# A change to a kernel

A Trainium2 kernel in raw Bass. Each change is traced through the code before it is run; then its result is given, and at the end why.

## The inputs

From the reference program:

~~~python
D_MODEL = 1024
BATCH = 1
SEQ = 256
DEPTH = 2
N_A_LAYERS = DEPTH // 2
N_B_LAYERS = DEPTH - N_A_LAYERS
EPS = 1e-6
D_FF = 2816
FFN_RES = 0.5
HGRN_HEADS = 8
HGRN_EXPAND = 128
HGRN_F_DIM = HGRN_HEADS * HGRN_EXPAND
HGRN_V_HEAD = D_MODEL // HGRN_HEADS
HGRN_CHUNK = 64
HGRN_IN_DIM = 2 * HGRN_F_DIM + 2 * D_MODEL
DIFF_HEADS = 8
DIFF_HEAD_DIM = D_MODEL // (2 * DIFF_HEADS)
DIFF_V_DIM = 2 * DIFF_HEAD_DIM
DIFF_Q_DIM = 2 * DIFF_HEADS * DIFF_HEAD_DIM
DIFF_KV_DIM = 2 * DIFF_HEADS * DIFF_HEAD_DIM + DIFF_HEADS * DIFF_V_DIM
Q_BLOCK = 128
N_BUCKETS = 32
MAX_DISTANCE = 128
kernel_name = "yoco_hgrn2_diffattn_macaron"
_drawn_inputs = setup_inputs
def setup_inputs(seed: int = 0) -> dict:
    key = jax.random.key(seed)
    ks = jax.random.split(key, 16)
    f32 = jnp.float32
    def nrm(k, shape, fan_in):
        return jax.random.normal(k, shape, f32) * fan_in ** -0.5
    def gain(k, shape):
        return 1.0 + 0.02 * jax.random.normal(k, shape, f32)
    return {
        "x": jax.random.normal(ks[0], (BATCH, SEQ, D_MODEL), f32),
        "norm_w": gain(ks[1], (DEPTH, 3, D_MODEL)),
        "ffn_w_in": nrm(ks[2], (DEPTH, 2, D_MODEL, 2 * D_FF), D_MODEL),
        "ffn_w_out": nrm(ks[3], (DEPTH, 2, D_FF, D_MODEL), D_FF),
        "hgrn_w_in": nrm(ks[4], (N_A_LAYERS, D_MODEL, HGRN_IN_DIM), D_MODEL),
        "hgrn_lower_bounds": 0.1 * jax.random.normal(ks[5], (DEPTH, HGRN_F_DIM), f32),
        "hgrn_gnorm_w": gain(ks[6], (N_A_LAYERS, HGRN_V_HEAD)),
        "hgrn_w_out": nrm(ks[7], (N_A_LAYERS, D_MODEL, D_MODEL), D_MODEL),
        "kv_norm_w": gain(ks[8], (D_MODEL,)),
        "w_kv": nrm(ks[9], (D_MODEL, DIFF_KV_DIM), D_MODEL),
        "rel_bias": 0.5 * jax.random.normal(ks[10], (N_BUCKETS, DIFF_HEADS), f32),
        "diff_w_q": nrm(ks[11], (N_B_LAYERS, D_MODEL, DIFF_Q_DIM), D_MODEL),
        "diff_lambda": 0.1 * jax.random.normal(ks[12], (N_B_LAYERS, 4, DIFF_HEAD_DIM), f32),
        "diff_subln_w": gain(ks[13], (N_B_LAYERS, DIFF_V_DIM)),
        "diff_w_out": nrm(ks[14], (N_B_LAYERS, D_MODEL, D_MODEL), D_MODEL),
        "final_norm_w": gain(ks[15], (D_MODEL,)),
    }
def setup_inputs(seed=0):
    import zlib
    import numpy as np
    out = dict(_drawn_inputs(seed))
    spreads = {}
    factors = {'hgrn_lower_bounds': 6.85,
     'hgrn_gnorm_w': 4.164,
     'kv_norm_w': 4.4,
     'diff_subln_w': 5.939,
     'final_norm_w': 2.862}
    for name, (base, spread) in spreads.items():
        noise = np.random.default_rng([zlib.crc32(name.encode()), seed]).standard_normal(out[name].shape)
        drawn = base * np.exp(spread * noise) if base else spread * noise
        out[name] = __import__('jax').numpy.asarray(drawn.astype(out[name].dtype))
    for name, factor in factors.items():
        out[name] = (out[name] * factor).astype(out[name].dtype)
    return out
~~~

## The kernel

This version passes the check below. Parts that the changes do not touch are left out, as marked.

~~~python
import math
import concourse.bass as bass
import numpy as np
from concourse import mybir
from concourse.alu_op_type import AluOpType as ALU
F32 = mybir.dt.float32
F32R = mybir.dt.float32r
U32 = mybir.dt.uint32
ACT = mybir.ActivationFunctionType
AX_X = mybir.AxisListType.X
ds = bass.ds
P = 128
EPS = 1e-6
MASKED = -3.0e38
CHUNK = 64
N_BUCKETS = 32
MAX_DISTANCE = 128
RING = 4
LOTS = 8
def shape_constants(T):
    ident = np.eye(P, dtype=np.float32)
    m, c = np.arange(P)[:, None], np.arange(P)[None, :]
# ... lines 23 to 29 left out
    bucket = np.where(rel < exact, rel, np.minimum(large, N_BUCKETS - 1))
    onehot = (np.arange(N_BUCKETS)[:, None] == bucket[None, :]).astype(np.float32)
    return {"c_ident": ident, "c_causal": causal, "c_resets": np.ascontiguousarray(resets),
            "c_onehot": onehot}
def trunk(nc, x, norm_w, ffn_w_in, ffn_w_out, hgrn_w_in, hgrn_lower_bounds, hgrn_gnorm_w,
          hgrn_w_out, kv_norm_w, w_kv, rel_bias, diff_w_q, diff_lambda, diff_subln_w,
          diff_w_out, final_norm_w, c_ident, c_causal, c_resets, c_onehot, out):
    _, T, D = x.shape
    F = ffn_w_out.shape[2]
    H = rel_bias.shape[1]
    KD, KF, TB = D // P, F // P, T // P
    NP_IN = F // 256
    NP_OUT = D // 256
    HP = H // 2
    DH = diff_lambda.shape[2]
    LAMBDA_INIT = 0.8 - 0.6 * math.exp(-0.3 * 1)
    assert T == 256 and D == 1024 and KF == 22 and H == 8 and DH == 64
    WHOLE = [(0, 4), (4, 4)]
    QUARTERS = [(0, [(0, 3), (3, 3)]), (6, [(0, 3), (3, 2)]),
                (11, [(0, 3), (3, 3)]), (17, [(0, 3), (3, 2)])]
    FFN_SLABS = 2 * NP_IN + 4 * NP_OUT
    S_FFN1 = 0
    S_HGRN = S_FFN1 + FFN_SLABS
    S_HOUT = S_HGRN + 4 * HP
    S_FFN2 = S_HOUT + NP_OUT
    S_KV = S_FFN2 + FFN_SLABS
    S_FFN3 = S_KV + 8
    S_DIFF = S_FFN3 + FFN_SLABS
    S_DOUT = S_DIFF + 4
    S_FFN4 = S_DOUT + NP_OUT
    S_END = S_FFN4 + FFN_SLABS
    FFNS = [(S_FFN1, 0), (S_FFN2, 1), (S_FFN3, 2), (S_FFN4, 3)]
    W_NORM = {0: 0, 1: KD, 2: 2 * KD, 3: 3 * KD, 4: 4 * KD, 5: 5 * KD, 6: 7 * KD}
    W_KV = 6 * KD
    W_LB = 8 * KD
    W_GN = 10 * KD
    W_SUB = W_GN + 1
    NCOL = W_SUB + 1
    VECTORS = [(norm_w.rearrange("l s (c p) -> (l s c) p", p=P), 0),
# ... lines 69 to 72 left out
    at = [16512]
    def place(name, shape, dt, offset=None):
        size = 4 * int(np.prod(shape[1:]))
        where = at[0] if offset is None else offset
        if offset is None:
            at[0] += -(-size // 32) * 32
        return nc.alloc_sbuf_tensor_at(name, list(shape), dt, offset=where), where
# ... lines 80 to 109 left out
    AX_, AY_ = at_hhi + 4 * KD * T, at_hlo + 4 * KD * T
    B2 = 4 * 512
    def scratch(name, shape, offset):
        return place(name, shape, F32, offset)[0]
# ... lines 114 to 126 left out
    state = scratch("state", [P, 2, 3, P], at_w + 512 + 5 * B2)
    fr, fg, kk, lg, bc, dm, dl, e0 = (
        scratch(n, [P, 2, T], at_z + j * B2) for j, n in enumerate(("fr", "fg", "kk", "lg", "bc", "dm", "dl", "e0")))
    e1, e2, e3, qr, sg, qq = (
        scratch(n, [P, 2, T], AX_ + j * B2) for j, n in enumerate(("e1", "e2", "e3", "qr", "sg", "qq")))
    qi, ki, kd, qe = (scratch(n, [P, 2, T], AY_ + j * B2) for j, n in enumerate(("qi", "ki", "kd", "qe")))
    o_sb = scratch("o_sb", [P, TB, 2, P], AY_ + 4 * B2)
    o_sq = scratch("o_sq", [P, TB, 2, P], AY_ + 5 * B2)
    bias = scratch("bias", [P, H, T], at_z)
    q_T = scratch("q_T", [P, 2 * HP, T], at_z + 8192)
    NS = P + T
    sc = scratch("sc", [P, 2, 2, NS], AX_)
    pr = scratch("pr", [P, 2, NS], AX_ + 4 * 4 * NS)
    pa = scratch("pa", [P, NS], AX_ + 6 * 4 * NS)
    p_T = scratch("p_T", [P, 2, NS], AY_)
    y_rows = scratch("y_rows", [P, TB, D], at_z)
    y_w = scratch("y_w", [P, KD, T], at_w)
    banks = [nc.alloc_psum_tensor(f"bank{b}", [P, 512], F32) for b in range(8)]
    bias_dram = nc.dram_tensor("bias_scratch", [H, T + P], F32, kind="Internal")
    bias_wide = nc.dram_tensor("bias_wide", [P, H * (T + P)], F32, kind="Internal")
    def sem(name):
        return nc.alloc_semaphore(name)
    lot_landed = [sem(f"lot_landed{j}") for j in range(LOTS)]
    hi_split, lo_split, slab_used = sem("hi_split"), sem("lo_split"), sem("slab_used")
    x_landed = [sem(f"x_landed{j}") for j in range(2)]
    vec_landed = [sem("vec_landed_sp"), sem("vec_landed_act")]
    ident_landed, hg_landed = sem("ident_landed"), sem("hg_landed")
    tab_landed, lam_landed = sem("tab_landed"), sem("lam_landed")
    ones_set, neg_set, aT_zeroed, brow_set = sem("ones_set"), sem("neg_set"), sem("aT_zeroed"), sem("brow_set")
    x_turned, vec_turned, cols_ready = sem("x_turned"), sem("vec_turned"), sem("cols_ready")
    brow_done, brow_ready, bias_stored, bias_widened, bias_landed = (
        sem("brow_done"), sem("brow_ready"), sem("bias_stored"), sem("bias_widened"), sem("bias_landed"))
    lb_step, lb_exp, lam_dot, lam_exp, lam_step = (
        sem("lb_step"), sem("lb_exp"), sem("lam_dot"), sem("lam_exp"), sem("lam_step"))
    resid_act = sem("resid_act")
    even_done, half_ready, resid_ready = sem("even_done"), sem("half_ready"), sem("resid_ready")
    xh_ready, xl_ready, kxh_ready, kxl_ready = (
        sem("xh_ready"), sem("xl_ready"), sem("kxh_ready"), sem("kxl_ready"))
    sumsq_step, stat_done, ms_ready, rstd_ready, diag_ready, rb_done, rb_ready = (
        sem("sumsq_step"), sem("stat_done"), sem("ms_ready"), sem("rstd_ready"), sem("diag_ready"),
        sem("rb_done"), sem("rb_ready"))
    gate_scaled, silu_ready, hid_ready, hidh_ready, hidl_ready = (
        sem("gate_scaled"), sem("silu_ready"), sem("hid_ready"), sem("hidh_ready"), sem("hidl_ready"))
    fr_ready, fsig_ready, f_ready, lg_ready, bc_ready, d_ready, k_ready = (
        sem("fr_ready"), sem("fsig_ready"), sem("f_ready"), sem("lg_ready"), sem("bc_ready"), sem("d_ready"), sem("k_ready"))
    qr_ready, qsig_ready, q_ready = sem("qr_ready"), sem("qsig_ready"), sem("q_ready")
    e_ready, ki_ready, kqd_ready = sem("e_ready"), sem("ki_ready"), sem("kqd_ready")
    coreA_done, kdr_ready, aT_ready, coreB_done, st_ready = (
        sem("coreA_done"), sem("kdr_ready"), sem("aT_ready"), sem("coreB_done"), sem("st_ready"))
    hv_ready, gsig_ready, hgate_ready = sem("hv_ready"), sem("gsig_ready"), sem("hgate_ready")
    o_done, o_ready, osq_ready, oss_ready, oms_ready, ors_ready, on_step = (
        sem("o_done"), sem("o_ready"), sem("osq_ready"), sem("oss_ready"), sem("oms_ready"), sem("ors_ready"), sem("on_step"))
    oT_done, oh_ready, ol_ready = sem("oT_done"), sem("oh_ready"), sem("ol_ready")
    kv_ready, qT_ready = sem("kv_ready"), sem("qT_ready")
    sc_done, sc_ready, nmx_ready, exp_ready, rcp_ready, rl_ready, pa_ready, pr_ready, pT_done, pT_ready = (
        sem("sc_done"), sem("sc_ready"), sem("nmx_ready"), sem("exp_ready"), sem("rcp_ready"), sem("rl_ready"),
        sem("pa_ready"), sem("pr_ready"), sem("pT_done"), sem("pT_ready"))
    yw_ready, y_turned, y_ready, y_stored = sem("yw_ready"), sem("y_turned"), sem("y_ready"), sem("y_stored")
    def fh(pair):
        return 2 * (pair % 2), 2 * (pair % 2) + 1
    def u_of(head, c):
        j = (c // 2) * 2 + head
        return banks[6 + c % 2][:, j * P:(j + 1) * P]
    def out_bank(m, c):
        return ((0, 1, 2, 3, 5, 6, 4, 7), (0, 1, 2, 3, 4, 6, 5, 7))[m][c]
    def turn_bank(m):
        return banks[(7, 5)[m]]
    block = nc.Block()
    block.__enter__()
    @block.sync
    def _(sp):
        def lot(s, i, b, src):
            m = 2 * s + b
            kc = src.shape[1]
            if m >= LOTS:
                sp.wait_ge(lo_split, m - LOTS + 1 + 8 * i)
            sp.dma_start(raw[:, m % LOTS, 0:kc, :], src).then_inc(lot_landed[m % LOTS], 16)
        def slab(s, i, w, k_first, lots, col):
            for b, (k0, kc) in enumerate(lots):
                lot(s, i, b, w[:, k_first + k0:k_first + k0 + kc, ds(col, 256)])
        def ffn(base, l, j):
            win = ffn_w_in[l, j].rearrange("(k p) n -> p k n", p=P)
            wout = ffn_w_out[l, j].rearrange("(k p) n -> p k n", p=P)
            def pair(s, i, col):
                slab(s, i, win, 0, WHOLE, col)
                slab(s + 1, i, win, 0, WHOLE, col + F)
            start = 0
            if base == 0:
                pair(0, 0, 0)
                slab(2, 0, win, 0, WHOLE, 256)
                sp.dma_start(table[:], rel_bias).then_inc(tab_landed, 16)
                sp.dma_start(onehot[:], c_onehot).then_inc(tab_landed, 16)
                sp.dma_start(lam_rows[:], diff_lambda[0].partition_broadcast(P)).then_inc(lam_landed, 16)
                sp.dma_start(causal[:], c_causal).then_inc(hg_landed, 16)
                sp.dma_start(resets[:], c_resets).then_inc(hg_landed, 16)
                slab(3, 0, win, 0, WHOLE, 256 + F)
                start = 2
            loops = (NP_IN - start) // 2
            with sp.Fori(0, loops) as i:
                pair(base + 2 * start, i, i * 512 + start * 256)
                pair(base + 2 * start + 2, i, i * 512 + (start + 1) * 256)
            if start + 2 * loops < NP_IN:
                pair(base + 2 * NP_IN - 2, 0, (NP_IN - 1) * 256)
            with sp.Fori(0, NP_OUT) as i:
                for q, (k_first, lots) in enumerate(QUARTERS):
                    slab(base + 2 * NP_IN + q, i, wout, k_first, lots, i * 256)
# ... lines 233 to 244 left out
        for dp in range(NP_OUT):
            slab(S_HOUT + dp, 0, who, 0, WHOLE, dp * 256)
        ffn(S_FFN2, 0, 1)
        wkv = w_kv.rearrange("(k p) n -> p k n", p=P)
# ... lines 249 to 266 left out
    def _(pe):
        mm = nc.tensor.matmul
        def three(o, whi, wlo, xhi, xlo, first, last):
            mm(o, whi, xhi, start=first, stop=False)
            mm(o, whi, xlo, start=False, stop=False)
            return mm(o, wlo, xhi, start=False, stop=last)
        def split_wait(s, i, b):
            pe.wait_ge(lo_split, 2 * s + b + 1 + 8 * i)
        def features(s, i, lots, outs, ahi, alo, k_first=0, first=True, last=True, act=None, middle=None):
            for g in range(2):
                for b, (k0, kc) in enumerate(lots):
                    if g == 0:
                        split_wait(s, i, b)
                    for k in range(k0, k0 + kc):
                        if act is not None and g == 0:
                            pe.wait_ge(act[0], act[1](k_first + k))
                        final = last and k == lots[-1][0] + lots[-1][1] - 1
                        wc = slice(g * P, (g + 1) * P)
                        ins = three(outs[g], w_hi[:, s % RING, k, wc], w_lo[:, s % RING, k, wc],
                                    ahi[:, k_first + k, :], alo[:, k_first + k, :],
                                    first and k == 0, final)
                if g == 0 and middle is not None:
                    ins.then_inc(middle, 1)
            ins.then_inc(slab_used, 1)
# ... lines 291 to 302 left out
        def two(bank):
            return [bank[:, 0:T], bank[:, T:2 * T]]
        def stat(r):
            pe.wait_ge(sumsq_step, 15 * r)
            for tb in range(TB):
                ins = mm(banks[4][:, tb:tb + 1], sumsq[:, tb * P:(tb + 1) * P], ones[:, 0:1],
                         start=True, stop=True)
            ins.then_inc(stat_done, 1)
        def spread(r):
            pe.wait_ge(diag_ready, r + 1)
            mm(banks[5][:, 0:T], ones[:], diag[:], start=True, stop=True).then_inc(rb_done, 1)
        def x_chunk(r):
            return (xl_ready, lambda k: 8 * r + k + 1)
        def ffn(base, f, r_in, r_out, stats):
            def pair(s, i, p, act=None, mid=()):
                g_bank, u_bank = fh(p)
                if p >= 2 or not isinstance(i, int):
                    pe.wait_ge(gate_scaled, NP_IN * f + p - 1 + 2 * i)
                features(s, i, WHOLE, two(banks[g_bank]), x_hi, x_lo, act=act)
                if mid and r_in:
                    stat(r_in)
                elif mid:
                    pe.wait_ge(tab_landed, 32)
                    mm(banks[3][0:H, 0:T], table[:], onehot[:], start=True, stop=True).then_inc(brow_done, 1)
                if p >= 2 or not isinstance(i, int):
                    pe.wait_ge(hid_ready, NP_IN * f + p - 1 + 2 * i)
                features(s + 1, i, WHOLE, two(banks[u_bank]), x_hi, x_lo)
                if mid:
                    spread(r_in)
            pair(base, 0, 0, act=x_chunk(r_in), mid=stats)
            if r_in == 0:
                pe.wait_ge(brow_ready, 1)
            pair(base + 2, 0, 1)
            with pe.Fori(0, 4) as i:
                pair(base + 4, i, 2)
                pair(base + 6, i, 3)
            pair(base + 20, 0, 10)
            sb = base + 2 * NP_IN
            def out_pair(s, i, c, wait):
                if wait:
                    pe.wait_ge(resid_ready, 8 * r_out + c + 1 - 4 + 1 + 2 * i)
                b = [banks[4 + c % 4][:, 0:T], banks[4 + (c + 1) % 4][:, 0:T]]
                for q, (k_first, lots) in enumerate(QUARTERS):
                    pe.wait_ge(hidl_ready, NP_IN * f + (NP_IN if q == 3 else NP_IN - 1))
                    features(s + q, i, lots, b, h_hi, h_lo, k_first=k_first, first=q == 0,
                             last=q == 3, middle=even_done if q == 3 else None)
            out_pair(sb, 0, 0, False)
            out_pair(sb + 4, 0, 2, False)
            out_pair(sb + 8, 0, 4, True)
            out_pair(sb + 12, 0, 6, True)
        def out_part(base, m, dp, g, k0, k1):
            o = banks[out_bank(m, 2 * dp + g)][:, 0:T]
            for k in range(k0, k1):
                if g == 0 and k % 4 == 0:
                    split_wait(base + dp, 0, k // 4)
                if g == 0:
                    pe.wait_ge(ol_ready, HP * m + k // 2 + 1)
                wc = slice(g * P, (g + 1) * P)
                ring = (base + dp) % RING
                ins = three(o, w_hi[:, ring, k, wc], w_lo[:, ring, k, wc], h_hi[:, k, :], h_lo[:, k, :],
                            k == 0, k == KD - 1)
            if k1 == KD:
                ins.then_inc(slab_used if g else even_done, 1)
        def mixer_out(base, m):
            for dp in range(NP_OUT):
                for g in range(2):
                    out_part(base, m, dp, g, KD - 2 if dp < NP_OUT - 1 else 0, KD)
        def turn_out(m, p):
            pe.wait_ge(on_step, (2 * (p + 1) if m == 0 else 2 * HP + p + 1))
            for head in range(2):
                for tb in range(TB):
                    ins = nc.tensor.transpose(turn_bank(m)[:, head * T + tb * P:head * T + (tb + 1) * P],
                                              o_sb[:, tb, head, :], ident[:])
            ins.then_inc(oT_done, 1)
        pe.wait_ge(ident_landed, 16)
        for c in range(KD):
            if c == 2:
                for q in range(2):
                    pe.wait_ge(vec_landed[q], 16 * 3)
                nc.tensor.transpose(banks[0][:, 0:NCOL], vec_rows[0:NCOL, :], ident[0:NCOL, 0:NCOL]).then_inc(vec_turned, 1)
            if c % 4 == 0:
                pe.wait_ge(x_landed[c // 4], 16)
            for tb in range(TB):
                ins = nc.tensor.transpose(banks[4 + c // 2][:, (c % 2) * T + tb * P:(c % 2) * T + (tb + 1) * P],
                                          x_rows[:, tb, c * P:(c + 1) * P], ident[:])
            if c % 2:
                ins.then_inc(x_turned, 1)
        pe.wait_ge(ones_set, 1)
        pe.wait_ge(cols_ready, 1)
        ffn(S_FFN1, 0, 0, 1, True)
        def core_a(i, after=True):
            pe.wait_ge(kqd_ready, i + 1)
            pe.wait_ge(ki_ready, i + 1)
            if after:
                pe.wait_ge(o_ready, i)
            for tb in range(TB):
                for head in range(2):
                    nc.tensor.transpose(banks[4][:, (2 * tb + head) * P:(2 * tb + head + 1) * P],
                                        kd[:, head, tb * P:(tb + 1) * P], ident[:])
            for head in range(2):
                for tb in range(TB):
                    t = slice(tb * P, (tb + 1) * P)
                    ins = mm(banks[5][:, (2 * head + tb) * P:(2 * head + tb + 1) * P], ki[:, head, t],
                             qi[:, head, t], start=True, stop=True)
            ins.then_inc(coreA_done, 1)
        def core_b(i):
            pe.wait_ge(kdr_ready, i + 1)
            pe.wait_ge(hv_ready, i + 1)
            for head in range(2):
                for c in range(3):
                    tok = slice(CHUNK * (c % 2), CHUNK * (c % 2) + CHUNK)
                    ins = mm(u_of(head, c), kd_rows[tok, c // 2, head, :],
                             hv[tok, c // 2, head * P:(head + 1) * P], start=True, stop=True)
            ins.then_inc(coreB_done, 1)
        def core_c(i):
            pe.wait_ge(aT_ready, i + 1)
            pe.wait_ge(st_ready, 6 * (i + 1))
            for tb in range(TB):
                for head in range(2):
                    lo = (2 * tb + head) * P
                    ins = mm(banks[4][:, lo:lo + P], a_T[:, head, tb, :], hv[:, tb, head * P:(head + 1) * P],
                             start=True, stop=tb == 0)
                    for c in (2 * tb, 2 * tb + 1):
                        if c:
                            rows = slice(CHUNK * (c % 2), CHUNK * (c % 2) + CHUNK)
                            ins = mm(banks[4][rows, lo:lo + P], qe[:, head, c * CHUNK:(c + 1) * CHUNK],
                                     state[:, head, c - 1, :], start=False, stop=True, skip_group_check=tb == 0)
            ins.then_inc(o_done, 1)
        features(S_HGRN, 0, WHOLE, two(banks[0]), x_hi, x_lo, act=x_chunk(1))
        stat(1)
        features(S_HGRN + 1, 0, WHOLE, two(banks[1]), x_hi, x_lo)
        spread(1)
        tokens(S_HGRN + 2, 0, banks[2], x_hi, x_lo)
        tokens(S_HGRN + 3, 0, banks[3], x_hi, x_lo)
        pe.wait_ge(fr_ready, 1)
        features(S_HGRN + 4, 0, WHOLE, two(banks[0]), x_hi, x_lo)
        core_a(0, after=False)
        def head_pair(s, i, n, last):
            pe.wait_ge(qr_ready, i + n)
            features(s + 1, i, WHOLE, two(banks[1]), x_hi, x_lo)
            core_b(i + n - 1)
            tokens(s + 2, i, banks[2], x_hi, x_lo)
            core_c(i + n - 1)
            pe.wait_ge(hgate_ready, i + n)
            tokens(s + 3, i, banks[3], x_hi, x_lo)
            if not last:
                pe.wait_ge(fr_ready, i + n + 1)
                features(s + 4, i, WHOLE, two(banks[0]), x_hi, x_lo)
                turn_out(0, i + n - 1)
                core_a(i + n)
        with pe.Fori(0, HP - 2) as i:
            head_pair(S_HGRN + 4, i, 1, False)
        last = HP - 1
        head_pair(S_HGRN + 4 * last, 0, last, True)
        turn_out(0, last - 1)
        pe.wait_ge(qr_ready, HP)
        out_part(S_HOUT, 0, 0, 0, 0, KD - 2)
        core_a(last)
        out_part(S_HOUT, 0, 0, 1, 0, KD - 2)
        core_b(last)
        pe.wait_ge(hgate_ready, HP)
        out_part(S_HOUT, 0, 1, 0, 0, KD - 2)
        core_c(last)
        out_part(S_HOUT, 0, 1, 1, 0, KD - 2)
        for g in range(2):
            out_part(S_HOUT, 0, 2, g, 0, KD - 2)
        turn_out(0, last)
        mixer_out(S_HOUT, 0)
        ffn(S_FFN2, 1, 2, 3, True)
        for j in range(8):
            if j >= 4:
                pe.wait_ge(kv_ready, j - 3)
            if j < 4:
                features(S_KV + j, 0, WHOLE, two(banks[j % 4]), kx_hi, kx_lo,
                         act=(kxl_ready, lambda k: k + 1) if j == 0 else None)
            else:
                tokens(S_KV + j, 0, banks[j % 4], kx_hi, kx_lo)
            if j == 0:
                stat(3)
            if j == 1:
                spread(3)
        pe.wait_ge(kv_ready, 8)
        ffn(S_FFN3, 2, 3, 4, False)
        def scores(h):
            pe.wait_ge(qT_ready, 2 if h < 4 else 4)
            if h >= 2:
                pe.wait_ge(sc_ready, 4 * (h - 1))
            rows = slice(DH * (h % 2), DH * (h % 2) + DH)
            for m in range(2):
                bank = banks[2 * (h % 2) + m]
                n = m * HP + h // 2
                mm(bank[:, 0:P], q_T[rows, n, 0:P], k_T[rows, n, 0:P], start=True, stop=True)
                ins = mm(bank[:, P:NS], q_T[rows, n, P:T], k_T[rows, n, 0:T], start=True, stop=True)
            ins.then_inc(sc_done, 1)
        def turn_probs(h):
            pe.wait_ge(pr_ready, 2 * (h + 1))
            for j in range(3):
                ins = nc.tensor.transpose(banks[4][:, j * P:(j + 1) * P], pr[:, h % 2, j * P:(j + 1) * P], ident[:])
            ins.then_inc(pT_done, 1)
        def values(h):
# ... lines 503 to 511 left out
            if h % 2:
                ins.then_inc(o_done, 1)
        for j in range(4):
            features(S_DIFF + j, 0, WHOLE, two(banks[j]), x_hi, x_lo,
                     act=x_chunk(4) if j == 0 else None)
            if j == 0:
                stat(4)
# ... lines 519 to 532 left out
        for dp in range(NP_OUT - 1):
            for g in range(2):
                out_part(S_DOUT, 1, dp, g, 0, KD - 2)
        mixer_out(S_DOUT, 1)
        ffn(S_FFN4, 3, 5, 6, True)
# ... lines 538 to 545 left out
    def _(act):
        A = nc.scalar.activation
        def split(s, i, lots):
            for b, (k0, kc) in enumerate(lots):
                split_lot(2 * s + b, i, k0, kc)
        def split_lot(m, i, k0, kc):
            s = m // 2
            act.wait_ge(lot_landed[m % LOTS], 16 * (m // LOTS + 1) + 16 * i)
            if m % 2 == 0 and s >= RING:
                act.wait_ge(slab_used, s - RING + 1 + 4 * i)
            A(w_hi[:, s % RING, k0:k0 + kc, :], raw[:, m % LOTS, 0:kc, :], ACT.Copy).then_inc(hi_split, 1)
# ... lines 557 to 564 left out
        def ffn(base, f, r_out):
            def pair(s, i, p, lots_g=WHOLE, lots_u=WHOLE):
                split(s + 4, i, lots_g)
                act.wait_ge(gate_scaled, NP_IN * f + p + 1 + 2 * i)
                A(gate_s[:, p % 2, :], gate_s[:, p % 2, :], ACT.Silu).then_inc(silu_ready, 1)
                split(s + 5, i, lots_u)
                act.wait_ge(hid_ready, NP_IN * f + p + 1 + 2 * i)
                A(h_hi[:, ds(2 * p + 4 * i, 2), :], gate_s[:, p % 2, :].rearrange("p (c t) -> p c t", c=2),
                  ACT.Copy).then_inc(hidh_ready, 1)
            pair(base, 0, 0)
            with act.Fori(0, 4) as i:
                pair(base + 2, i, 1)
                pair(base + 4, i, 2)
            pair(base + 18, 0, 9, QUARTERS[0][1], QUARTERS[1][1])
            pair(base + 20, 0, 10, QUARTERS[2][1], QUARTERS[3][1])
            sb = base + 2 * NP_IN
            def out_pair(s, i, dp, lots4):
                for q in range(3):
                    if lots4[q]:
                        split(s + 4 + q, i, lots4[q])
                for g in range(2):
                    if r_out < 6:
                        x_high(r_out, 2 * dp + g, i, 2)
                if lots4[3]:
                    split(s + 7, i, lots4[3])
            with act.Fori(0, NP_OUT - 1) as i:
                out_pair(sb, i, 0, [q[1] for q in QUARTERS])
            nxt = sb + 4 * NP_OUT
            out_pair(nxt - 4, 0, NP_OUT - 1, [WHOLE if nxt + q < S_END else None for q in range(4)])
        def mixer_out(base, r_out):
            for c in range(KD):
                x_high(r_out, c)
                if c == KD - 3:
                    split(base + RING, 0, WHOLE)
            for q in range(1, RING):
                split(base + RING + q, 0, WHOLE)
        def o_square(n):
            act.wait_ge(o_ready, n)
            A(o_sq[:], o_sb[:], ACT.Square).then_inc(osq_ready, 1)
        def o_high(m, n, p, w):
            act.wait_ge(oT_done, n)
            A(h_hi[:, ds(2 * p, 2), :], turn_bank(m)[:].rearrange("p (c t) -> p c t", c=2), ACT.Copy,
              scale=w).then_inc(oh_ready, 1)
        def x_first(c):
            A(x_hi[:, c, :], resid[:, c, :], ACT.Copy,
              scale=cols[:, c + W_NORM[0]:c + W_NORM[0] + 1]).then_inc(xh_ready, 1)
# ... lines 611 to 629 left out
        act.wait_ge(resid_ready, 8)
        x_first(4)
        x_first(5)
        split_lot(1, 0, 4, 4)
        resid_chunks(3)
        split(1, 0, WHOLE)
        for tb in range(TB):
            ins = A(x_rows[:, tb, :], x_rows[:, tb, :], ACT.Square, accum_out=m_sq[:, tb:tb + 1])
        ins.then_inc(stat_done, 1)
        for s in range(2, 4):
            split(s, 0, WHOLE)
        act.wait_ge(lb_step, 2)
        A(lb_tmp[:, 2:4, :], lb_tmp[:, 0:2, :], ACT.Exp).then_inc(lb_exp, 1)
        act.wait_ge(lam_dot, 1)
        A(lam4[:, 2:4], lam4[:, 0:2], ACT.Exp).then_inc(lam_exp, 1)
        act.wait_ge(brow_ready, 1)
        act.wait_ge(brow_set, 1)
        act.dma_start(bias_dram[:, :], bias_rows[:]).then_inc(bias_stored, 16)
        ffn(S_FFN1, 0, 1)
        act.wait_ge(bias_stored, 16)
        act.dma_start(bias_wide[:, :], bias_dram.ap().rearrange("h r -> (h r)").partition_broadcast(P)
                      ).then_inc(bias_widened, 16)
        def head_pair(s, i, prev, first):
            n = i + (0 if first else prev + 1)
            split(s + 4, i, WHOLE)
            act.wait_ge(fr_ready, n + 1)
            A(fg[:], fr[:], ACT.Sigmoid).then_inc(fsig_ready, 1)
            split(s + 5, i, WHOLE)
            act.wait_ge(qr_ready, n + 1)
            A(sg[:], qr[:], ACT.Sigmoid).then_inc(qsig_ready, 1)
            act.wait_ge(f_ready, n + 1)
            A(lg[:], fg[:], ACT.Ln).then_inc(lg_ready, 1)
            act.wait_ge(d_ready, n + 1)
            A(e2[:], dm[:], ACT.Exp, scale=-1.0).then_inc(e_ready, 1)
            A(e3[:], dl[:], ACT.Exp).then_inc(e_ready, 1)
            A(e1[:], dm[:], ACT.Exp).then_inc(e_ready, 1)
            A(e0[:], bc[:], ACT.Exp).then_inc(e_ready, 1)
            split(s + 6, i, WHOLE)
            if not first:
                o_square(i + prev + 1)
            split(s + 7, i, WHOLE)
            act.wait_ge(slab_used, s + 4 + 4 * i)
            if not first:
                act.wait_ge(on_step, 2 * (i + prev + 1))
            for tb in range(TB):
                ins = A(hgate[:, tb, :], banks[3][:, tb * 256:(tb + 1) * 256], ACT.Sigmoid, scale=r_col[:, tb:tb + 1])
            ins.then_inc(gsig_ready, 1)
            if not first:
                o_high(0, i + prev + 1, i + prev, cols[:, W_GN:W_GN + 1])
        head_pair(S_HGRN, 0, -1, True)
        with act.Fori(0, HP - 1) as i:
            head_pair(S_HGRN + 4, i, 0, False)
        o_square(HP)
        o_high(0, HP, HP - 1, cols[:, W_GN:W_GN + 1])
        mixer_out(S_HOUT, 2)
        ffn(S_FFN2, 1, 3)
        for j in range(8):
            split(S_KV + j + 4, 0, WHOLE)
        ffn(S_FFN3, 2, 4)
        act.wait_ge(bias_widened, 16)
        act.dma_start(bias[:], bass.AP(bias_wide, P - 1, [[H * (T + P) - 1, P], [T + P, H], [1, T]])
                      ).then_inc(bias_landed, 16)
        def exps(h):
            act.wait_ge(nmx_ready, h + 1)
            if h >= 1:
                act.wait_ge(rcp_ready, h)
            for m in range(2):
                for blk, (a, b) in enumerate(((0, P), (P, NS))):
                    j = 2 * m + blk
                    ins = A(sc[:, h % 2, m, a:b], sc[:, h % 2, m, a:b], ACT.Exp, bias=neg_mx[:, j:j + 1],
                            accum_out=p_sum[:, j:j + 1])
            ins.then_inc(exp_ready, 1)
        for j in range(3):
            split(S_DIFF + j + 4, 0, WHOLE)
        exps(0)
        split(S_DIFF + 7, 0, WHOLE)
        for h in range(H):
# ... lines 707 to 710 left out
            if h % 2:
                act.wait_ge(o_done, HP + h // 2 + 1)
                if h >= 3:
                    act.wait_ge(oT_done, HP + h // 2)
# ... lines 715 to 725 left out
    def _(dve):
        V = nc.vector
        def split(s, i, lots):
            for b, (k0, kc) in enumerate(lots):
                split_lot(2 * s + b, i, k0, kc)
        def split_lot(m, i, k0, kc):
            s = m // 2
            dve.wait_ge(hi_split, m + 1 + 8 * i)
            V.tensor_tensor(w_lo[:, s % RING, k0:k0 + kc, :], raw[:, m % LOTS, 0:kc, :],
                            w_hi[:, s % RING, k0:k0 + kc, :].bitcast(F32), ALU.subtract).then_inc(lo_split, 1)
# ... lines 736 to 744 left out
        def bcast(ap):
            return ap[:].unsqueeze(1).to_broadcast([P, 2, T])
        def pair_ap(ap):
            return ap.rearrange("p (c t) -> p c t", c=2)
        def ms(r):
            dve.wait_ge(stat_done, r + 1)
            V.tensor_scalar(m_sq, banks[4][:, 0:2] if r else m_sq, 1.0 / D, EPS, ALU.mult, ALU.add).then_inc(ms_ready, 1)
        def diagonal(r):
            dve.wait_ge(rstd_ready, r + 1)
            for tb in range(TB):
                ins = V.tensor_scalar(diag[:, tb * P:(tb + 1) * P], ident[:], r_col[:, tb:tb + 1], None, ALU.mult)
            ins.then_inc(diag_ready, 1)
        def rb_copy(r):
            dve.wait_ge(rb_done, r + 1)
            V.tensor_copy(rstd_b[:], banks[5][:, 0:T]).then_inc(rb_ready, 1)
        def ffn(base, f, r_in, r_out, stats, n_rb):
            def pair(s, i, p, lots_g=WHOLE, lots_u=WHOLE, first=False):
                if first and stats:
                    if r_in:
                        ms(r_in)
                    split(s + 4, i, lots_g)
                    if r_in:
                        diagonal(r_in)
                    rb_copy(r_in)
                    dve.wait_ge(rb_ready, n_rb)
                dve.wait_ge(slab_used, s + 1 + 4 * i)
                g_bank, u_bank = fh(p)
                V.tensor_tensor(pair_ap(gate_s[:, p % 2, :]), pair_ap(banks[g_bank][:]), bcast(rstd_b),
                                ALU.mult).then_inc(gate_scaled, 1)
                if not (first and stats):
                    split(s + 4, i, lots_g)
                dve.wait_ge(slab_used, s + 2 + 4 * i)
                dve.wait_ge(silu_ready, NP_IN * f + p + 1 + 2 * i)
                V.tensor_tensor(gate_s[:, p % 2, :], gate_s[:, p % 2, :], banks[u_bank][:],
                                ALU.mult).then_inc(hid_ready, 1)
                split(s + 5, i, lots_u)
                dve.wait_ge(hidh_ready, NP_IN * f + p + 1 + 2 * i)
                hh = h_hi[:, ds(2 * p + 4 * i, 2), :]
                V.tensor_tensor(h_lo[:, ds(2 * p + 4 * i, 2), :], pair_ap(gate_s[:, p % 2, :]), hh.bitcast(F32),
                                ALU.subtract).then_inc(hidl_ready, 1)
            pair(base, 0, 0, first=True)
            with dve.Fori(0, 4) as i:
                pair(base + 2, i, 1)
                pair(base + 4, i, 2)
            pair(base + 18, 0, 9, QUARTERS[0][1], QUARTERS[1][1])
            pair(base + 20, 0, 10, QUARTERS[2][1], QUARTERS[3][1])
            sb = base + 2 * NP_IN
            def chunk(s, c, g, done):
                done()
                V.scalar_tensor_tensor(half_out[:, g, :], banks[4 + c % 4][:, 0:T], 0.5, rstd_b[:], ALU.mult,
                                       ALU.mult).then_inc(half_ready, 1)
                dve.wait_ge(half_ready, 8 * f + c + 1)
                V.tensor_tensor(resid[:, c, :], resid[:, c, :], half_out[:, g, :], ALU.add).then_inc(resid_ready, 1)
                if r_out < 6:
                    x_low(r_out, c)
                else:
                    dve.wait_ge(resid_ready, 8 * r_out + c + 1)
                    V.tensor_scalar(y_w[:, c, :], resid[:, c, :], cols[:, W_NORM[6] + c:W_NORM[6] + c + 1], None,
                                    ALU.mult).then_inc(yw_ready, 1)
            for dp in range(NP_OUT):
                s = sb + 4 * dp
                nxt = [(q, s + 4 + q, QUARTERS[q][1] if dp < NP_OUT - 1 else WHOLE) for q in range(4)]
                for q, ns, lots in nxt[:3]:
                    if ns < S_END:
                        split(ns, 0, lots)
                chunk(s, 2 * dp, 0, lambda: dve.wait_ge(even_done, NP_OUT * (r_out - 1) + dp + 1))
                chunk(s, 2 * dp + 1, 1, lambda: dve.wait_ge(slab_used, s + 4))
                if nxt[3][1] < S_END:
                    split(nxt[3][1], 0, nxt[3][2])
        def mixer_out(base, m, r_out):
            for c in range(KD):
# ... lines 816 to 819 left out
                V.tensor_tensor(resid[:, c, :], resid[:, c, :], banks[out_bank(m, c)][:, 0:T], ALU.add).then_inc(resid_ready, 1)
                if c not in (0, KD - 2):
                    x_low(r_out, c - 1)
                if c == KD - 3:
# ... lines 824 to 828 left out
        def o_norm(n, gated):
            dve.wait_ge(osq_ready, n)
            V.tensor_reduce(o_ss.rearrange("p (b h) -> p b h", b=TB), o_sq[:], AX_X, ALU.add).then_inc(oss_ready, 1)
            dve.wait_ge(oss_ready, n)
            V.tensor_scalar(o_ms, o_ss, 1.0 / P, EPS, ALU.mult, ALU.add).then_inc(oms_ready, 1)
        def o_scale(n, gated, n_step):
            dve.wait_ge(ors_ready, n)
            rs = o_rs.unsqueeze(2).to_broadcast([P, 4, P])
            flat = o_sb[:].rearrange("p b h e -> p (b h) e")
            V.tensor_tensor(flat, flat, rs, ALU.mult).then_inc(on_step, 1)
            if gated:
                dve.wait_ge(on_step, n_step - 1)
                V.tensor_tensor(o_sb[:].rearrange("p b h e -> p b (h e)"), o_sb[:].rearrange("p b h e -> p b (h e)"),
                                hgate[:], ALU.mult).then_inc(on_step, 1)
        def o_low(m, n, p, w):
            dve.wait_ge(oh_ready, n)
            V.scalar_tensor_tensor(h_lo[:, ds(2 * p, 2), :], pair_ap(turn_bank(m)[:]), w,
                                   h_hi[:, ds(2 * p, 2), :].bitcast(F32), ALU.mult, ALU.subtract).then_inc(ol_ready, 1)
        def resid_chunks(j):
            dve.wait_ge(x_turned, j + 1)
            for c in (2 * j, 2 * j + 1):
                V.tensor_copy(resid[:, c, :], banks[4 + j][:, (c % 2) * T:(c % 2 + 1) * T]).then_inc(resid_ready, 2)
# ... lines 851 to 891 left out
        dve.wait_ge(lam_step, 1)
        V.tensor_scalar(neg_lam, neg_lam, -LAMBDA_INIT, None, ALU.add).then_inc(lam_step, 1)
        V.tensor_scalar(sub_w, cols[:, W_SUB:W_SUB + 1], 1.0 - LAMBDA_INIT, None, ALU.mult).then_inc(lam_step, 1)
        ffn(S_FFN1, 0, 0, 1, True, 1)
        dve.wait_ge(hg_landed, 32)
# ... lines 897 to 899 left out
        def by_chunk(ap):
            return ap[:].rearrange("p h (c j) -> p (h c) j", j=CHUNK)
        def a_evac(n):
            dve.wait_ge(coreA_done, n + 1)
            V.tensor_copy(kd_rows[:].rearrange("p b h e -> p (b h e)"), banks[4][:]).then_inc(kdr_ready, 1)
            V.copy_predicated(a_T[:].rearrange("p h b e -> p (h b) e"),
                              causal[:].bitcast(U32).unsqueeze(1).to_broadcast([P, 4, P]),
                              banks[5][:].rearrange("p (j e) -> p j e", j=4)).then_inc(aT_ready, 1)
        def b_evac(n):
# ... lines 909 to 911 left out
            for c in (1, 2):
                for head in range(2):
                    dve.wait_ge(st_ready, 6 * n + 2 * c + head - 1)
                    V.scalar_tensor_tensor(state[:, head, c, :], state[:, head, c - 1, :],
                                           e0[:, head, c * CHUNK + CHUNK - 1:c * CHUNK + CHUNK],
                                           u_of(head, c), ALU.mult, ALU.add).then_inc(st_ready, 1)
        def c_evac(n):
            dve.wait_ge(o_done, n + 1)
            V.tensor_copy(o_sb[:].rearrange("p b h e -> p (b h e)"), banks[4][:]).then_inc(o_ready, 1)
        def head_pair(s, i, prev, first):
            n = i + (0 if first else prev + 1)
            pv = None if first else i + prev
            if first:
                ms(1)
                split(s + 4, i, WHOLE)
                diagonal(1)
                rb_copy(1)
                dve.wait_ge(rb_ready, 2)
            dve.wait_ge(slab_used, s + 1 + 4 * i)
            V.tensor_tensor(fr[:], pair_ap(banks[0][:]), bcast(rstd_b), ALU.mult).then_inc(fr_ready, 1)
            if not first:
                split(s + 4, i, WHOLE)
                a_evac(pv)
            dve.wait_ge(slab_used, s + 2 + 4 * i)
            V.tensor_tensor(qr[:], pair_ap(banks[1][:]), bcast(rstd_b), ALU.mult).then_inc(qr_ready, 1)
            split(s + 5, i, WHOLE)
            if not first:
                b_evac(pv)
            dve.wait_ge(fsig_ready, n + 1)
            for head in range(2):
                hc = 2 * n + head
                ins = V.tensor_scalar(fg[:, head, :], fg[:, head, :], small[:, ds(hc + 16, 1)], small[:, ds(hc + 8, 1)],
                                      ALU.mult, ALU.add)
            ins.then_inc(f_ready, 1)
            dve.wait_ge(f_ready, n + 1)
            V.tensor_scalar(kk[:], fg[:], -1.0, 1.0, ALU.mult, ALU.add).then_inc(k_ready, 1)
            dve.wait_ge(lg_ready, n + 1)
            V.tensor_tensor_scan(bc[:].rearrange("p h t -> p (h t)"), resets[:], lg[:].rearrange("p h t -> p (h t)"),
                                 0.0, ALU.mult, ALU.add).then_inc(bc_ready, 1)
            dve.wait_ge(bc_ready, n + 1)
            b3 = by_chunk(bc)
            V.tensor_tensor(by_chunk(dm), b3, b3[:, :, CHUNK // 2 - 1:CHUNK // 2].to_broadcast([P, 8, CHUNK]), ALU.subtract)
            V.tensor_tensor(by_chunk(dl), b3[:, :, CHUNK - 1:CHUNK].to_broadcast([P, 8, CHUNK]), b3, ALU.subtract).then_inc(d_ready, 1)
            split(s + 6, i, WHOLE)
            if not first:
                c_evac(pv)
            dve.wait_ge(slab_used, s + 3 + 4 * i)
            for tb in range(TB):
                ins = V.tensor_scalar(hv[:, tb, :], banks[2][:, tb * 256:(tb + 1) * 256], r_col[:, tb:tb + 1], None, ALU.mult)
            ins.then_inc(hv_ready, 1)
            if not first:
                o_norm(pv + 1, True)
            dve.wait_ge(e_ready, 4 * n + 1)
            dve.wait_ge(k_ready, n + 1)
            V.tensor_tensor(ki[:], kk[:], e2[:], ALU.mult).then_inc(ki_ready, 1)
            if not first:
                o_scale(pv + 1, True, 2 * (pv + 1))
            split(s + 7, i, WHOLE)
            dve.wait_ge(gsig_ready, n + 1)
            for tb in range(TB):
                ins = V.scalar_tensor_tensor(hgate[:, tb, :], banks[3][:, tb * 256:(tb + 1) * 256], r_col[:, tb:tb + 1],
                                             hgate[:, tb, :], ALU.mult, ALU.mult)
            ins.then_inc(hgate_ready, 1)
            if not first:
                o_low(0, pv + 1, pv, cols[:, W_GN:W_GN + 1])
        head_pair(S_HGRN, 0, -1, True)
        with dve.Fori(0, HP - 1) as i:
            head_pair(S_HGRN + 4, i, 0, False)
        last = HP - 1
        a_evac(last)
        b_evac(last)
        c_evac(last)
        o_norm(HP, True)
        dve.wait_ge(hgate_ready, HP)
        o_scale(HP, True, 2 * HP)
        o_low(0, HP, last, cols[:, W_GN:W_GN + 1])
        mixer_out(S_HOUT, 0, 2)
        ffn(S_FFN2, 1, 2, 3, True, 3)
        ms(3)
        split(S_KV + 4, 0, WHOLE)
        diagonal(3)
        rb_copy(3)
        dve.wait_ge(rb_ready, 4)
        for j in range(8):
            dve.wait_ge(slab_used, S_KV + j + 1)
            if j < 4:
                V.tensor_tensor(k_T[:, 2 * j:2 * j + 2, :], pair_ap(banks[j % 4][:]), bcast(rstd_b), ALU.mult).then_inc(kv_ready, 1)
            else:
                for tb in range(TB):
                    ins = V.tensor_scalar(v_all[:, tb, (j - 4) * 256:(j - 3) * 256], banks[j % 4][:, tb * 256:(tb + 1) * 256],
                                          r_col[:, tb:tb + 1], None, ALU.mult)
                ins.then_inc(kv_ready, 1)
            if j > 0:
                split(S_KV + j + 4, 0, WHOLE)
        ffn(S_FFN3, 2, 3, 4, False, 4)
        def add_bias(h):
# ... lines 1008 to 1014 left out
            dve.wait_ge(sc_ready, 4 * (h + 1))
            V.tensor_scalar(neg_mx, neg_mx, -1.0, None, ALU.mult).then_inc(nmx_ready, 1)
        def q_evac(j):
            n = (0, HP, 2, HP + 2)[j]
            dve.wait_ge(slab_used, S_DIFF + j + 1)
            V.scalar_tensor_tensor(q_T[:, n:n + 2, :], pair_ap(banks[j][:]), DH ** -0.5, bcast(rstd_b),
                                   ALU.mult, ALU.mult).then_inc(qT_ready, 1)
# ... lines 1022 to 1036 left out
        for h in range(H):
# ... lines 1038 to 1041 left out
            dve.wait_ge(rcp_ready, h + 1)
            V.tensor_scalar(p_rl[:, 0:2], p_rcp[:, 2:4], neg_lam, None, ALU.mult).then_inc(rl_ready, 1)
            for blk, (a, b) in enumerate(((0, P), (P, NS))):
                V.tensor_scalar(pa[:, a:b], sc[:, h % 2, 0, a:b], p_rcp[:, blk:blk + 1], None, ALU.mult).then_inc(pa_ready, 1)
            dve.wait_ge(rl_ready, h + 1)
            dve.wait_ge(pa_ready, 2 * (h + 1))
# ... lines 1048 to 1055 left out
        o_norm(2 * HP, False)
        o_scale(2 * HP, False, 0)
        o_low(1, 2 * HP, HP - 1, sub_w)
        mixer_out(S_DOUT, 1, 5)
        ffn(S_FFN4, 3, 5, 6, True, 6)
        ms(6)
        dve.wait_ge(y_turned, 1)
        dve.wait_ge(rstd_ready, 7)
        dve.wait_ge(y_ready, 2)
        for half in range(2):
            V.tensor_scalar(y_rows[:, 1, half * 512:(half + 1) * 512], banks[2 + half][:], r_col[:, 1:2], None,
                            ALU.mult).then_inc(y_ready, 1)
    @block.gpsimd
    def _(pool):
        G = nc.gpsimd
        G.memset(ones[:], 1.0).then_inc(ones_set, 1)
        G.memset(neg_half, -0.5).then_inc(neg_set, 1)
        G.memset(bias_rows[:, T:T + P], MASKED).then_inc(brow_set, 1)
        G.memset(a_T[:], 0.0).then_inc(aT_zeroed, 1)
        pool.wait_ge(neg_set, 1)
        def stats(r):
            pool.wait_ge(resid_ready, 8 * r + 1)
            G.tensor_tensor(sumsq[:], resid[:, 0, :], resid[:, 0, :], ALU.mult).then_inc(sumsq_step, 1)
            with pool.Fori(1, KD) as c:
                pool.wait_ge(resid_ready, c + 8 * r + 1)
                pool.wait_ge(sumsq_step, c * 2 + 15 * r - 16)
                G.tensor_tensor(square[:], resid[:, ds(c, 1), :], resid[:, ds(c, 1), :], ALU.mult).then_inc(sumsq_step, 1)
                pool.wait_ge(sumsq_step, c * 2 + 15 * r - 15)
                G.tensor_tensor(sumsq[:], sumsq[:], square[:], ALU.add).then_inc(sumsq_step, 1)
            pool.wait_ge(ms_ready, r + 1)
            G.tensor_tensor(r_col, m_sq, neg_half[:, 0:2], ALU.pow).then_inc(rstd_ready, 1)
        def o_rstd(n):
            pool.wait_ge(oms_ready, n)
            G.tensor_tensor(o_rs, o_ms, neg_half, ALU.pow).then_inc(ors_ready, 1)
        def head_pair(n, prev):
            pool.wait_ge(qsig_ready, n + 1)
            G.tensor_tensor(qq[:], qr[:], sg[:], ALU.mult).then_inc(q_ready, 1)
            pool.wait_ge(e_ready, 4 * n + 2)
            pool.wait_ge(k_ready, n + 1)
            if prev is not None:
                pool.wait_ge(o_done, prev + 1)
            G.tensor_tensor(kd[:], kk[:], e3[:], ALU.mult)
            pool.wait_ge(e_ready, 4 * n + 3)
            pool.wait_ge(q_ready, n + 1)
            G.tensor_tensor(qi[:], qq[:], e1[:], ALU.mult)
            pool.wait_ge(e_ready, 4 * n + 4)
            G.tensor_tensor(qe[:], qq[:], e0[:], ALU.mult).then_inc(kqd_ready, 1)
            if prev is not None:
                o_rstd(prev + 1)
        pool.wait_ge(ms_ready, 1)
        G.tensor_tensor(r_col, m_sq, neg_half[:, 0:2], ALU.pow).then_inc(rstd_ready, 1)
        stats(1)
        head_pair(0, None)
        with pool.Fori(1, HP) as n:
            head_pair(n, n - 1)
        o_rstd(HP)
        for r in (2, 3, 4):
            stats(r)
        for p in range(HP):
            o_rstd(HP + p + 1)
        stats(5)
        stats(6)
    block.__exit__(None, None, None)
_INS = ["x", "norm_w", "ffn_w_in", "ffn_w_out", "hgrn_w_in", "hgrn_lower_bounds", "hgrn_gnorm_w", "hgrn_w_out",
        "kv_norm_w", "w_kv", "rel_bias", "diff_w_q", "diff_lambda", "diff_subln_w", "diff_w_out", "final_norm_w"]
def kernel(**inputs):
    import concourse.bacc as _bacc
    from concourse.bass_utils import run_bass_kernel_spmd as _run
    nc = _bacc.Bacc("TRN2", target_bir_lowering=False, num_devices=1)
    arrays, args = {}, []
    given = {name: np.ascontiguousarray(inputs[name]) for name in _INS}
    given.update(shape_constants(given["x"].shape[1]))
    for name, a in given.items():
        arrays[f"in_{name}"] = a
        args.append(nc.dram_tensor(f"in_{name}", a.shape, mybir.dt.from_np(a.dtype), kind="ExternalInput").ap())
    shape = given["x"].shape
    args.append(nc.dram_tensor("out_y", shape, F32, kind="ExternalOutput").ap())
    trunk(nc, *args)
    r = _run(nc, [arrays], core_ids=[0])
    return r.results[0]["out_y"]
~~~

## The check

Each version is built for the chip and then run in the instruction-level simulator with its race detector on. The run must end, and the outputs must be finite and agree with the reference within bounds. A version can fail by a data race, a semaphore race, a deadlock, NaN or inf, wrong values, a read of memory that it has not written, or a refusal by the build. The simulator fills memory that was never written with NaN and refuses most reads of bytes that still belong to an earlier tile.

## Change 1, to the kernel above

~~~diff
--- before.py
+++ after.py
@@ -170,7 +170,7 @@
     fr_ready, fsig_ready, f_ready, lg_ready, bc_ready, d_ready, k_ready = (
         sem("fr_ready"), sem("fsig_ready"), sem("f_ready"), sem("lg_ready"), sem("bc_ready"), sem("d_ready"), sem("k_ready"))
     qr_ready, qsig_ready, q_ready = sem("qr_ready"), sem("qsig_ready"), sem("q_ready")
-    e_ready, ki_ready, kqd_ready = sem("e_ready"), sem("ki_ready"), sem("kqd_ready")
+    e_ready, ki_ready, kqi_ready, qe_ready = sem("e_ready"), sem("ki_ready"), sem("kqi_ready"), sem("qe_ready")
     coreA_done, kdr_ready, aT_ready, coreB_done, st_ready = (
         sem("coreA_done"), sem("kdr_ready"), sem("aT_ready"), sem("coreB_done"), sem("st_ready"))
     hv_ready, gsig_ready, hgate_ready = sem("hv_ready"), sem("gsig_ready"), sem("hgate_ready")
@@ -391,7 +391,7 @@
         pe.wait_ge(cols_ready, 1)
         ffn(S_FFN1, 0, 0, 1, True)
         def core_a(i, after=True):
-            pe.wait_ge(kqd_ready, i + 1)
+            pe.wait_ge(kqi_ready, i + 1)
             pe.wait_ge(ki_ready, i + 1)
             if after:
                 pe.wait_ge(o_ready, i)
@@ -416,6 +416,7 @@
             ins.then_inc(coreB_done, 1)
         def core_c(i):
             pe.wait_ge(aT_ready, i + 1)
+            pe.wait_ge(qe_ready, i + 1)
             pe.wait_ge(st_ready, 6 * (i + 1))
             for tb in range(TB):
                 for head in range(2):
@@ -454,11 +455,13 @@
             head_pair(S_HGRN + 4, i, 1, False)
         last = HP - 1
         head_pair(S_HGRN + 4 * last, 0, last, True)
+        pe.wait_ge(qr_ready, HP)
+        out_part(S_HOUT, 0, 0, 0, 0, KD - 4)
         turn_out(0, last - 1)
-        pe.wait_ge(qr_ready, HP)
-        out_part(S_HOUT, 0, 0, 0, 0, KD - 2)
+        out_part(S_HOUT, 0, 0, 1, 0, KD - 4)
         core_a(last)
-        out_part(S_HOUT, 0, 0, 1, 0, KD - 2)
+        for g in range(2):
+            out_part(S_HOUT, 0, 0, g, KD - 4, KD - 2)
         core_b(last)
         pe.wait_ge(hgate_ready, HP)
         out_part(S_HOUT, 0, 1, 0, 0, KD - 2)
@@ -664,9 +667,9 @@
             A(e3[:], dl[:], ACT.Exp).then_inc(e_ready, 1)
             A(e1[:], dm[:], ACT.Exp).then_inc(e_ready, 1)
             A(e0[:], bc[:], ACT.Exp).then_inc(e_ready, 1)
-            split(s + 6, i, WHOLE)
             if not first:
                 o_square(i + prev + 1)
+            split(s + 6, i, WHOLE)
             split(s + 7, i, WHOLE)
             act.wait_ge(slab_used, s + 4 + 4 * i)
             if not first:
@@ -952,7 +955,6 @@
             b3 = by_chunk(bc)
             V.tensor_tensor(by_chunk(dm), b3, b3[:, :, CHUNK // 2 - 1:CHUNK // 2].to_broadcast([P, 8, CHUNK]), ALU.subtract)
             V.tensor_tensor(by_chunk(dl), b3[:, :, CHUNK - 1:CHUNK].to_broadcast([P, 8, CHUNK]), b3, ALU.subtract).then_inc(d_ready, 1)
-            split(s + 6, i, WHOLE)
             if not first:
                 c_evac(pv)
             dve.wait_ge(slab_used, s + 3 + 4 * i)
@@ -966,6 +968,7 @@
             V.tensor_tensor(ki[:], kk[:], e2[:], ALU.mult).then_inc(ki_ready, 1)
             if not first:
                 o_scale(pv + 1, True, 2 * (pv + 1))
+            split(s + 6, i, WHOLE)
             split(s + 7, i, WHOLE)
             dve.wait_ge(gsig_ready, n + 1)
             for tb in range(TB):
@@ -1089,19 +1092,21 @@
             G.tensor_tensor(o_rs, o_ms, neg_half, ALU.pow).then_inc(ors_ready, 1)
         def head_pair(n, prev):
             pool.wait_ge(qsig_ready, n + 1)
+            if prev is not None:
+                pool.wait_ge(qe_ready, prev + 1)
             G.tensor_tensor(qq[:], qr[:], sg[:], ALU.mult).then_inc(q_ready, 1)
             pool.wait_ge(e_ready, 4 * n + 2)
             pool.wait_ge(k_ready, n + 1)
             if prev is not None:
-                pool.wait_ge(o_done, prev + 1)
+                pool.wait_ge(coreA_done, prev + 1)
             G.tensor_tensor(kd[:], kk[:], e3[:], ALU.mult)
             pool.wait_ge(e_ready, 4 * n + 3)
             pool.wait_ge(q_ready, n + 1)
-            G.tensor_tensor(qi[:], qq[:], e1[:], ALU.mult)
+            G.tensor_tensor(qi[:], qq[:], e1[:], ALU.mult).then_inc(kqi_ready, 1)
             pool.wait_ge(e_ready, 4 * n + 4)
-            G.tensor_tensor(qe[:], qq[:], e0[:], ALU.mult).then_inc(kqd_ready, 1)
             if prev is not None:
                 o_rstd(prev + 1)
+            G.tensor_tensor(qe[:], qq[:], e0[:], ALU.mult).then_inc(qe_ready, 1)
         pool.wait_ge(ms_ready, 1)
         G.tensor_tensor(r_col, m_sq, neg_half[:, 0:2], ALU.pow).then_inc(rstd_ready, 1)
         stats(1)
~~~

### Trace

1. The hunks, in the diff's order.
 - Semaphores: `kqd_ready` becomes `kqi_ready` and `qe_ready`, one more in all.
 - `core_a` waits on `kqi_ready`; it reads `kd`, `ki`, `qi` and writes banks 4 and 5.
 - `core_c` gains `qe_ready >= i + 1`; it reads `a_T`, `hv`, `qe`, `state` and writes bank 4.
 - PE tail: `out_part(S_HOUT, 0, 0, ...)` is cut at KD - 4 around `turn_out(0, last - 1)` and `core_a(last)`; banks 0, 1, 7, 4, 5.
 - ACT `head_pair`: `o_square` goes ahead of `split(s + 6)`.
 - DVE `head_pair`: `split(s + 6)` goes behind `o_scale`.
 - Pool `head_pair`: `qq` gains a `qe_ready` wait, `kd` waits on `coreA_done` in place of `o_done`, `qi` carries `kqi_ready`, and `qe` moves behind `o_rstd` with `qe_ready`.

2. Names and counts. `kqd_ready` is used only in `core_a` and at the `qe` product, and both uses are replaced. Each new semaphore gets one increment per trip, HP = 4 in total. `core_a(3)` needs `kqi_ready` 4 and `core_c(3)` needs `qe_ready` 4; Pool trips 0..3 supply both. All increments of each come from Pool alone, so no two engines meet a wait. The sum of semaphores stays under the 256 on the core, of which some are reserved.

3. Does `kqi_ready` cover `kd`? Pool issues `kd` and then `qi`, with the increment on `qi` only. Core k handles its 16 partitions of both in order, and the Trainium skill's GPSIMD page says completion requires all eight cores, so `qi` completing means each core has finished its earlier share of `kd`. That holds for PE's reads.

4. Overwrites of `kd` and `qi` at trip n. Their readers are the transposes and matmuls of `core_a(n-1)`, whose last matmul increments `coreA_done`. `pool.wait_ge(coreA_done, prev + 1)` asks n at trip n; matmuls complete in program order, so both buffers are free. `qq` at trip n is last read by `qe(n-1)`, and `qe_ready >= n` covers it.

5. Overwrite of `qe` at trip n. Its reader is `core_c(n-1)`. Without the `o_done` wait, does anything order it? `o_rstd(prev + 1)` waits `oms_ready >= n`, which follows `oss_ready`, `osq_ready`, `o_square`, `o_ready` and `o_done >= n`. The product sits behind that wait on Pool, and the chain orders it.

6. Deadlock in the new loop, trip n = 1. Pool issues `qe(0)` with no `o_rstd` before it. PE `core_c(0)` needs `qe_ready` 1, `aT_ready` 1 and `st_ready` 6. DVE trip 1 supplies the latter two through `a_evac(0)` and `b_evac(0)` (partly left out; `st_ready` counts six per trip). `c_evac(0)` then gives `o_ready` 1, `o_square(1)` runs on ACT, `o_norm(1)` on DVE, `o_rstd(1)` on Pool, then `qe(1)`. ACT has issued all four e products before `o_square`, so Pool is not blocked ahead of `o_rstd`. Trips 2 and 3 have the same shape one number higher.

7. Moved splits. `tokens(s + 2)` in trip n uses a slab split in trip n-1, so `core_c(n-1)` needs nothing from the delayed `split(s + 6)`. On both engines the lot order remains s+4, s+5, s+6, s+7, so `hi_split` and `lo_split` keep their numbering; SP merely waits longer for `lo_split`. `o_sq` is rewritten after `d_ready >= n + 1`, which DVE posts after its previous trip's reduce.

8. PE tail. `out_part(..., 0, KD - 4)` reaches k = 3, asking `ol_ready` 3 // 2 + 1 = 2, given by pairs 0 and 1. k = 4 and 5 ask 3, which needs `turn_out(0, 2)`; that now comes before those k. `wait_ge(qr_ready, HP)` still precedes the first write of banks 0 and 1, and DVE posts it without needing `turn_out(0, 2)`. Bank 7 is rewritten by `core_b(3)` only after the g = 0 piece at k = 4 has waited `ol_ready` 3, that is, after `o_low` read it. Banks 0 and 1 are started once, at k == 0.

9. What else did `kqd_ready` imply? Previously `coreA_done >= n` meant `qe(n-1)` was finished, since `core_a` waited on it. Who writes the inputs of `qe`? `qq` is settled in step 4. `e0` is written by ACT: `A(e0[:], bc[:], ACT.Exp)`. Question: is ACT's `e0` of trip n still ordered behind Pool's read in `qe(n-1)`?

10. ACT's waits ahead of that write at trip n are slab and lot waits, `fr_ready`, `qr_ready`, `f_ready` and `d_ready`, each at n + 1. `d_ready` n + 1 comes from DVE after `a_evac(n-1)`, which waits `coreA_done >= n`. `core_a(n-1)` waits `kqi_ready >= n`, which Pool raises at `qi(n-1)`. Pool's `qe(n-1)` is later in that queue, so this path no longer reaches it.

11. Other routes.
 - Through `b_evac(n-1)`: `core_b(n-1)` waits `kdr_ready` and `hv_ready`, and PE issues it before `core_c(n-1)`. DVE's own `e0` reads there are covered by `d_ready`.
 - Through slabs: ACT's `split(s + 5)` needs `slab_used` s + 2, which `features(s + 1)` posts in PE's head pair before `core_b(n-1)`. The earlier `core_c(n-2)` proves only `qe_ready` n - 1.
 - Through `ors_ready`: DVE trip n-1 waits `o_rstd(n-1)`, which now precedes `qe(n-1)` on Pool.
 - Through `o_ready`: `c_evac(n-1)` and `o_square(n)` would prove `qe_ready` n, but both come after the `e0` write.
 - SP's lots depend on `lo_split` only, whose needed value comes from DVE trip n-1.

 The left-out lines of `b_evac` could hold a wait, but its six `st_ready` steps only need the first state copy there; nothing printed shows a wait reaching `qe`.

12. With numbers, n = 1: Pool `qe(0)` reads `e0` under `e_ready >= 4`, and ACT overwrites `e0` after `d_ready >= 2`. `coreA_done` 1 needs `kqi_ready` 1, not `qe_ready` 1. The same holds for n = 2 and 3, where `qe(n-1)` is also delayed by `o_rstd`. The waits on `qe_ready` sit in `core_c` and Pool itself, neither ahead of that ACT write.

13. The sibling tables: `e1` is read by `qi` and `e3` by `kd`, both proven by `kqi_ready`. `e2` is read by DVE in `ki`, before the later `d_ready`. `sg` and `qr` are read by `qq`, which precedes `qi`; DVE rewrites `qr` after `a_evac`. Only `e0` is left open.

14. Weighing: no cycle, no bad count, and no illegal operand was found. The one fault is a write-after-read on `e0` between ACT and Pool in every trip from 1 on. In practice Pool usually gets there long before, so values would probably stay right, but no semaphore orders the pair, and the race detector is on. The forecast is a data race on `e0`; the remaining doubt is whether the detector reports accesses that are far apart in time.

Verdict before the run: it fails with a data race (chance of passing: 14 in 100).

### Result

The version failed with a data race.

~~~text
RaceCondition: Single-core race (core 0)
WRITE(e0_92) without proper synchronization with prior op READ(e0_92) which is Pool instruction #30, but this WRITE is only synchronized with Pool instructions through #29.
Prior Instruction I-10458 :  PL TensorTensor wait:S[e_ready]>=4 out=[dt.float32@qe_102_set:[[512, 128], [1, 512]]] in=[dt.float32@qq_98_set:[[512, 128], [1, 512]], dt.float32@e0_92_set:[[512, 128], [1, 512]]] op=AluOpType.mult  update:S[qe_ready]++1
Current Instruction I-7856 : ACT Activation out=[dt.float32@e0_92_set:[[512, 128], [1, 512]]] in=[dt.float32@bc_89_set:[[512, 128], [1, 512]], 0, 1, 0] func=ActivationFunctionType.Exp  update:S[e_ready]++1
~~~

## Trying a fix

Steps 9 to 12 found it: the message's READ is Pool's `qe` product, which waits `e_ready` >= 4 and posts `qe_ready`; its WRITE is ACT's next `e0` exponential. ACT's knowledge ends at Pool #29, one short of #30. ACT must wait for `qe_ready` n before that write.

~~~diff
--- before.py
+++ after.py
@@ -667,4 +667,6 @@
             A(e3[:], dl[:], ACT.Exp).then_inc(e_ready, 1)
             A(e1[:], dm[:], ACT.Exp).then_inc(e_ready, 1)
+            if not first:
+                act.wait_ge(qe_ready, n)
             A(e0[:], bc[:], ACT.Exp).then_inc(e_ready, 1)
             if not first:
~~~

At trip n the new wait is satisfied only by `qe(n-1)`, the read being overwritten. That product needs `e_ready` 4n and, from n = 2, `o_rstd(n-1)`; ACT and DVE supply both in trip n-1, so no cycle forms. The next `qe_ready` increment needs the new `e0`, so it follows the wait. No semaphore or buffer is added. The remaining risk is a second race that the first one hid, perhaps involving a left-out line. Chance of passing: 89 in 100.

The patched version passed the check.

The run bears out the cause: with the wait added, no race on `e0` or anything else is reported (simulator only; the patched version was not run on a chip). It cures the fault. It gives up one overlap: ACT's `e0` write now follows Pool's previous `qe`. The `o_square` and the splits queued behind it already did, since `o_square(n)` waits `o_ready` n, which `core_c(n-1)` and its wait for `qe_ready` n precede. The rest of the change stays. The same wait on DVE before `d_ready` is posted would also order the pair, but that was not run.

## Why change 1 failed

In the passing kernel the increment that `core_a` waits for, `kqd_ready`, sat on `qe`. So `coreA_done`, then `a_evac`, then `d_ready` carried proof to ACT that `qe` had read `e0`.

The deciding rule, from the message and the Trainium skill's architecture overview, is that engines are ordered only through semaphores. A chip has the same unordered write-after-read and could spoil `qe`; whether timing would expose it is not run.

The trace in hindsight. Steps 9, 10 and 12 decided it, and they hold: what else `kqd_ready` implied, ACT's waits followed back to `qi`, and the pair of accesses that the run then reported.

One clause of step 11 is false: `c_evac(n-1)` sits behind the `d_ready` post in DVE's queue, and with `split(s + 6)` moved no wait there puts it after ACT's `e0` write. Only `o_square(n)` follows that write, and ACT sees `o_ready` only there, so the conclusion stands. Recounted: `coreA_done >= n` at trip n, `ol_ready` 2 at k = 3 and 3 at k = 4.

Step 11 left a doubt over the unseen lines of `b_evac`; the message settles that no hidden wait reaches `qe`. Step 6 also leaned on those lines, and the pass of the patched version settles its freedom from deadlock in the simulator. Step 14's "values would probably stay right" is a guess that no run tests; its doubt about the detector is settled.

To carry over. When a completion increment moves from the last instruction of a group to an earlier one, list every buffer the later instruction reads or writes. Check that no later write to what it reads, and no later read or write of what it writes, on whatever engine, relied on the old increment, directly or through a chain of waits.
